# A change to a kernel

A Trainium2 kernel in Tile. Each change is traced through the code before it is run; then its result is given, and at the end why.

## The inputs

From the reference program:

~~~python
D_MODEL = 2048
BATCH = 1
SEQ = 256
DEPTH = 2
N_MIXERS = 2
EPS = 1e-6
DA_HEADS = 8
DA_HEAD_DIM = 128
DA_V_DIM = 2 * DA_HEAD_DIM
DA_QK_WIDTH = DA_HEADS * 2 * DA_HEAD_DIM
DA_V_WIDTH = DA_HEADS * DA_V_DIM
ROPE_THETA = 500000.0
ROPE_DIM = DA_HEAD_DIM // 4
Q_BLOCK = 128
SSM_D_INNER = 2 * D_MODEL
SSM_HEAD_DIM = 64
SSM_HEADS = SSM_D_INNER // SSM_HEAD_DIM
SSM_GROUPS = 8
SSM_HPG = SSM_HEADS // SSM_GROUPS
SSM_D_STATE = 128
SSM_CONV = 4
SSM_CHUNK = 128
SSM_CONV_DIM = SSM_D_INNER + 2 * SSM_GROUPS * SSM_D_STATE
SSM_IN_DIM = SSM_D_INNER + SSM_CONV_DIM + SSM_HEADS
D_FF = 4 * D_MODEL
N_ATTN_LAYERS = (DEPTH + 1) // 2
N_SSM_LAYERS = DEPTH // 2
kernel_name = "hybrid_diffattn_mamba2_sqrelu"
_drawn_inputs = setup_inputs
def setup_inputs(seed: int = 0) -> dict:
    key = jax.random.key(seed)
    ks = jax.random.split(key, 20)
    f32 = jnp.float32
    nrm = lambda k, shape, scale: jax.random.normal(k, shape, f32) * scale
    dt0 = jnp.exp(jax.random.uniform(ks[11], (N_SSM_LAYERS, SSM_HEADS), f32, math.log(1e-3), math.log(1e-1)))
    return {
        "x": nrm(ks[0], (BATCH, SEQ, D_MODEL), 1.0),
        "mixer_norm": 1.0 + nrm(ks[1], (DEPTH, D_MODEL), 0.02),
        "mlp_norm": 1.0 + nrm(ks[2], (DEPTH, D_MODEL), 0.02),
        "attn_w_qkv": nrm(ks[3], (N_ATTN_LAYERS, D_MODEL, 2 * DA_QK_WIDTH + DA_V_WIDTH), D_MODEL ** -0.5),
        "attn_q_norm": 1.0 + nrm(ks[4], (N_ATTN_LAYERS, DA_HEAD_DIM), 0.02),
        "attn_k_norm": 1.0 + nrm(ks[5], (N_ATTN_LAYERS, DA_HEAD_DIM), 0.02),
        "attn_lambda": nrm(ks[6], (N_ATTN_LAYERS, 4, DA_HEAD_DIM), 0.1),
        "attn_subln": 1.0 + nrm(ks[7], (N_ATTN_LAYERS, DA_V_DIM), 0.02),
        "attn_w_o": nrm(ks[8], (N_ATTN_LAYERS, DA_V_WIDTH, D_MODEL), DA_V_WIDTH ** -0.5),
        "ssm_w_in": nrm(ks[9], (N_SSM_LAYERS, D_MODEL, SSM_IN_DIM), D_MODEL ** -0.5),
        "ssm_conv_w": nrm(ks[10], (N_SSM_LAYERS, SSM_CONV, SSM_CONV_DIM), SSM_CONV ** -0.5),
        "ssm_conv_b": nrm(ks[12], (N_SSM_LAYERS, SSM_CONV_DIM), 0.02),
        "ssm_dt_bias": dt0 + jnp.log(-jnp.expm1(-dt0)),
        "ssm_a_log": jnp.log(jax.random.uniform(ks[13], (N_SSM_LAYERS, SSM_HEADS), f32, 1.0, 16.0)),
        "ssm_d": 1.0 + nrm(ks[14], (N_SSM_LAYERS, SSM_HEADS), 0.02),
        "ssm_norm": 1.0 + nrm(ks[15], (N_SSM_LAYERS, SSM_D_INNER), 0.02),
        "ssm_w_out": nrm(ks[16], (N_SSM_LAYERS, SSM_D_INNER, D_MODEL), SSM_D_INNER ** -0.5),
        "mlp_w1": nrm(ks[17], (DEPTH, D_MODEL, D_FF), D_MODEL ** -0.5),
        "mlp_w2": nrm(ks[18], (DEPTH, D_FF, D_MODEL), D_FF ** -0.5),
    }
def setup_inputs(seed=0):
    import zlib
    import numpy as np
    out = dict(_drawn_inputs(seed))
    spreads = {}
    factors = {'attn_q_norm': 3.415,
     'attn_k_norm': 3.028,
     'attn_subln': 3.479,
     'ssm_conv_b': 4.205,
     'ssm_d': 8.0,
     'ssm_norm': 5.602}
    for name, (base, spread) in spreads.items():
        noise = np.random.default_rng([zlib.crc32(name.encode()), seed]).standard_normal(out[name].shape)
        drawn = base * np.exp(spread * noise) if base else spread * noise
        out[name] = __import__('jax').numpy.asarray(drawn.astype(out[name].dtype))
    for name, factor in factors.items():
        out[name] = (out[name] * factor).astype(out[name].dtype)
    return out
~~~

## The kernel

This version passes the check below.

~~~python
import math
from collections import deque
from contextlib import ExitStack
import numpy as np
import concourse.bass as bass
import concourse.tile as tile
from concourse import mybir
from concourse.masks import make_identity
from concourse._compat import with_exitstack
F32 = mybir.dt.float32
F32R = mybir.dt.float32r
BF16 = mybir.dt.bfloat16
AF = mybir.ActivationFunctionType
ALU = mybir.AluOpType
AX = mybir.AxisListType
PSUM = bass.MemoryType.PSUM
P = 128
T = 256
D = 2048
KT = D // P
NH = 8
HD = 128
FF = 8192
EPS = 1e-6
LAM_INIT = 0.8 - 0.6 * math.exp(-0.3 * 0)
ROPE_DIM = 32
ROPE_THETA = 500000.0
NG = 8
HPG = 8
SP = 64
MASKED = -1.0e30
C_MIX0, C_MLP0, C_MIX1, C_MLP1 = 0, 16, 32, 48
C_QG, C_KG, C_LAM, C_SUB = 64, 65, 66, 70
C_CW = 72
C_CB = C_CW + 48 * 4
C_DTB = C_CB + 48
C_ALOG = C_DTB + 1
C_SN = C_ALOG + 1
C_DS = C_SN + 32
NPAR = C_DS + 32
def bc(ap, n):
    return ap.unsqueeze(1).broadcast_to([ap.shape[0], n, ap.shape[1]])
def bc_in(ap, n):
    return ap.unsqueeze(2).broadcast_to([ap.shape[0], ap.shape[1], n])
class Side:
    def __init__(self):
        self.queues = (deque(), deque())
    def add(self, gen, slow=False):
        self.queues[slow].append(gen)
    def tick(self):
        for q in self.queues:
            while q:
                try:
                    next(q[0])
                    break
                except StopIteration:
                    q.popleft()
    def drain(self):
        while any(self.queues):
            self.tick()
def wait(n):
    for _ in range(n):
        yield
@with_exitstack
def trunk_kernel(ctx: ExitStack, tc: tile.TileContext, x, par, rope, qkv, wo, w10, w20, win, wdt, wout, w11, w21, out):
    nc = tc.nc
    V, S, G, PE = nc.vector, nc.scalar, nc.gpsimd, nc.tensor
    const = ctx.enter_context(tc.tile_pool(name="const", bufs=1))
    actp = ctx.enter_context(tc.tile_pool(name="actp", bufs=1))
    wp = ctx.enter_context(tc.tile_pool(name="wp", bufs=1))
    ps_mm = ctx.enter_context(tc.tile_pool(name="ps_mm", bufs=3, space=PSUM))
    ps_ax = ctx.enter_context(tc.tile_pool(name="ps_ax", bufs=3, space=PSUM))
    ps_2b = ctx.enter_context(tc.tile_pool(name="ps_2b", bufs=1, space=PSUM))
    S.preload_act_table_set("natural_log_exp_and_others")
    pa = const.tile([P, NPAR], F32, name="pa")
    nc.scalar.dma_start(out=pa, in_=par)
    ident = const.tile([P, P], F32, name="ident")
    make_identity(nc, ident)
    ones_r = const.tile([P, P], F32R, name="ones_r")
    V.memset(ones_r.bitcast(F32), 1.0)
    ones = ones_r.bitcast(F32)
    tri = const.tile([P, P], F32, name="tri")
    G.affine_select(out=tri, in_=ones, pattern=[[1, P]], compare_op=ALU.is_ge, fill=0.0, base=0, channel_multiplier=-1)
    eps_c = const.tile([P, 1], F32, name="eps_c")
    V.memset(eps_c, EPS)
    def aux():
        return ps_ax.tile([P, 512], F32, tag="aux", bufs=2, name="aux")
    def aux1():
        return ps_ax.tile([P, 512], F32, tag="aux1", bufs=1, name="aux1")
    def split(src, t):
        S.copy(out=t[:, 0, :], in_=src)
        V.tensor_tensor(out=t[:, 1, :], in0=src, in1=t[:, 0, :].bitcast(F32), op=ALU.subtract)
    def sums(out, t):
        for i in range(2):
            PE.matmul(out, lhsT=ones_r, rhs=t[:, i, :], start=(i == 0), stop=(i == 1))
    side = Side()
    h = [const.tile([P, 2, T], F32, name=f"h{j}") for j in range(KT // 2)]
    sqacc = const.tile([P, 2, T], F32, name="sqacc")
    def sub_block(raw, acts, acc, start, stop):
        wh = wp.tile([P, 1024], F32R, tag="wh", bufs=5, name="wh")
        wl = wp.tile([P, 1024], F32R, tag="wl", bufs=4, name="wl")
        S.copy(out=wh, in_=raw)
        V.tensor_tensor(out=wl, in0=raw, in1=wh.bitcast(F32), op=ALU.subtract)
        for k, (hi, lo) in enumerate(acts):
            w = wh[:, k * P:(k + 1) * P]
            PE.matmul(acc, lhsT=w, rhs=hi, start=(start and k == 0), stop=False)
            PE.matmul(acc, lhsT=w, rhs=lo, start=False, stop=False)
            if k % 4 == 3:
                side.tick()
        for k, (hi, lo) in enumerate(acts):
            PE.matmul(acc, lhsT=wl[:, k * P:(k + 1) * P], rhs=hi, start=False, stop=(stop and k == 7))
        side.tick()
    def load(src):
        raws = []
        for s in range(2):
            raw = wp.tile([P, 1024], F32, tag="raw", bufs=5, name="raw")
            nc.sync.dma_start(out=raw, in_=src[:, s * 1024:(s + 1) * 1024])
            raws.append(raw)
        return raws
    def block(src, acts, acc):
        raw = load(src)
        for s in range(2):
            sub_block(raw[s], acts[8 * s:8 * s + 8], acc, s == 0, s == 1)
    def pair(src, b, acts):
        pp = ps_mm.tile([P, 2, T], F32, tag="mm", name="pp")
        for t in range(2):
            block(src[b + t], acts, pp[:, t, :])
        return pp
    def half_pair(src, acts):
        pp = ps_mm.tile([P, 2, T], F32, tag="mm", name="pp")
        raw = load(src)
        for t in range(2):
            sub_block(raw[t], acts, pp[:, t, :], True, True)
        return pp
    def act_pair():
        t = actp.tile([P, 2, 2, T], F32R, tag="act", bufs=16, name="act")
        return t, [(t[:, j, 0, :], t[:, j, 1, :]) for j in range(2)]
    def split_pair(src):
        t, parts = act_pair()
        S.copy(out=t[:, :, 0, :], in_=src)
        V.tensor_tensor(out=t[:, :, 1, :], in0=src, in1=t[:, :, 0, :].bitcast(F32), op=ALU.subtract)
        return parts
    def norm_input(j, gain):
        if j == 0:
            S.activation(sqacc, h[j], AF.Square)
        else:
            sq = const.tile([P, 2, T], F32, tag="nsq", bufs=1, name="nsq")
            S.activation(sq, h[j], AF.Square)
            G.tensor_tensor(out=sqacc, in0=sqacc, in1=sq, op=ALU.add)
        t, parts = act_pair()
        for i in range(2):
            g = pa[:, gain + 2 * j + i:gain + 2 * j + i + 1]
            S.activation(t[:, i, 0, :], h[j][:, i, :], AF.Identity, scale=g)
            V.scalar_tensor_tensor(out=t[:, i, 1, :], in0=h[j][:, i, :], scalar=g, in1=t[:, i, 0, :].bitcast(F32),
                                   op0=ALU.mult, op1=ALU.subtract)
        return parts
    def rsqrt(pool, t, n, tag, bufs=1):
        y = pool.tile([P, n], F32, tag=tag + "y", bufs=bufs, name="rs_y")
        c = pool.tile([P, n], F32, tag=tag + "c", bufs=bufs, name="rs_c")
        S.activation(y, t, AF.Ln)
        S.activation(y, y, AF.Exp, scale=-0.5)
        S.activation(c, y, AF.Square)
        V.scalar_tensor_tensor(out=c, in0=c, scalar=-0.5, in1=t, op0=ALU.mult, op1=ALU.mult)
        V.scalar_tensor_tensor(out=c, in0=c, scalar=1.5, in1=y, op0=ALU.add, op1=ALU.mult)
        return c
    mean = const.tile([P, T], F32, name="mean")
    rstd = const.tile([P, T], F32, name="rstd")
    def norm_stats():
        V.tensor_tensor(out=mean, in0=sqacc[:, 0, :], in1=sqacc[:, 1, :], op=ALU.add)
        parts = const.tile([P, 2, T], F32R, tag="nsq", bufs=1, name="nss")
        split(mean, parts)
        yield from wait(2)
        ss = aux()
        sums(ss[:, 0:T], parts)
        yield
        V.tensor_scalar(out=mean, in0=ss[:, 0:T], scalar1=1.0 / D, scalar2=EPS, op0=ALU.mult, op1=ALU.add)
        c = rsqrt(const, mean, T, "n")
        V.tensor_copy(out=rstd, in_=c)
        yield
    def residual(pp, j):
        V.tensor_tensor(out=h[j], in0=pp, in1=h[j], op=ALU.add)
    xs = []
    for j in range(KT // 2):
        nc.sync.dma_start(out=h[j], in_=x[j])
        xs += norm_input(j, C_MIX0)
    with tc.tile_pool(name="att", bufs=1) as ap:
        ident_b = ap.tile([P, P], BF16, name="ident_b")
        V.tensor_copy(out=ident_b, in_=ident)
        mask_f = ap.tile([P, P], F32, name="mask_f")
        V.memset(mask_f, 0.0)
        G.affine_select(out=mask_f, in_=mask_f, pattern=[[-1, P]], compare_op=ALU.is_ge, fill=MASKED, base=0, channel_multiplier=1)
        mask_b = ap.tile([P, P], BF16, name="mask_b")
        V.tensor_copy(out=mask_b, in_=mask_f)
        rp = ap.tile([ROPE_DIM, 2, T], F32, name="rp")
        nc.scalar.dma_start(out=rp, in_=rope)
        qg = ap.tile([P, 1], F32, name="qg")
        V.tensor_scalar_mul(qg, pa[:, C_QG:C_QG + 1], HD ** -0.5)
        kg = pa[:, C_KG:C_KG + 1]
        gsub = ap.tile([P, 2], F32, name="gsub")
        V.tensor_scalar_mul(gsub, pa[:, C_SUB:C_SUB + 2], 1.0 - LAM_INIT)
        epsm = ap.tile([P, T], F32, name="epsm")
        rtok = ap.tile([P, 2], F32, name="rtok")
        neglam = ap.tile([P, 1], F32, name="neglam")
        def setup():
            yield from norm_stats()
            V.tensor_scalar_mul(epsm, mean, EPS)
            yield
            rt = aux()
            for t in range(2):
                PE.matmul(rt[:, t:t + 1], lhsT=rstd[:, t * P:(t + 1) * P], rhs=ident[:, 0:1], start=True, stop=True)
            V.tensor_copy(out=rtok, in_=rt[:, 0:2])
            yield
            lp = ap.tile([P, 2], F32, name="lp")
            V.tensor_tensor(out=lp, in0=pa[:, C_LAM:C_LAM + 4:2], in1=pa[:, C_LAM + 1:C_LAM + 4:2], op=ALU.mult)
            ls = aux()
            PE.matmul(ls[:, 0:2], lhsT=ones, rhs=lp, start=True, stop=True)
            le = ap.tile([P, 2], F32, name="le")
            S.activation(le, ls[:, 0:2], AF.Exp)
            V.scalar_tensor_tensor(out=neglam, in0=le[:, 1:2], scalar=-LAM_INIT, in1=le[:, 0:1], op0=ALU.add, op1=ALU.subtract)
            yield
        def qk_norm(pp, g, dst):
            sq = ap.tile([P, 2 * T], F32, tag="qt", bufs=2, name="sq")
            S.activation(sq, pp.rearrange("p a b -> p (a b)"), AF.Square)
            yield
            parts = ap.tile([P, 2, 2 * T], F32R, tag="sqr", bufs=1, name="sqr")
            split(sq, parts)
            yield from wait(2)
            ss = aux1()
            sums(ss, parts)
            yield
            t = ap.tile([P, 2, T], F32, tag="qt", bufs=2, name="qt")
            V.scalar_tensor_tensor(out=t, in0=ss.rearrange("p (a b) -> p a b", a=2), scalar=1.0 / HD, in1=bc(epsm, 2),
                                   op0=ALU.mult, op1=ALU.add)
            y = rsqrt(ap, t.rearrange("p a b -> p (a b)"), 2 * T, "sq", 1)
            yield
            V.scalar_tensor_tensor(out=dst, in0=pp, scalar=g, in1=y.rearrange("p (a b) -> p a b", a=2),
                                   op0=ALU.mult, op1=ALU.mult)
            yield
        def qk_work(pk, qkn, st):
            yield from qk_norm(pk, kg, qkn[:, 2:4, :])
            sh = ap.tile([ROPE_DIM, 4, T], F32, tag="sh", bufs=1, name="sh")
            r = qkn[0:ROPE_DIM]
            V.stream_shuffle(sh, r, mask=[(i + 16) % 32 for i in range(32)])
            yield
            V.tensor_tensor(out=r, in0=r, in1=bc(rp[:, 0, :], 4), op=ALU.mult)
            yield
            V.tensor_tensor(out=sh, in0=sh, in1=bc(rp[:, 1, :], 4), op=ALU.mult)
            yield
            V.tensor_tensor(out=r, in0=r, in1=sh, op=ALU.add)
            yield
            st.append(True)
        def av_work(hd, pv, qkn, st, parts_out):
            vt = ap.tile([P, 2, T], F32, tag="vt", bufs=1, name="vt")
            S.copy(out=vt, in_=pv)
            yield from wait(2)
            pvt = aux().rearrange("p (a b c) -> p a b c", a=2, b=2)
            for tb in range(2):
                for dv in range(2):
                    PE.transpose(pvt[:, tb, dv, :], vt[:, dv, tb * P:(tb + 1) * P], ident)
            v = ap.tile([P, 2, T], F32, tag="v", bufs=2, name="v")
            for tb in range(2):
                S.activation(v[:, tb, :], pvt[:, tb].rearrange("p a b -> p (a b)"), AF.Identity, scale=rtok[:, tb:tb + 1])
            yield
            while not st:
                yield
            yield
            sc = ps_2b.tile([P, 2, 512], F32, tag="two", name="sc")
            for c in range(2):
                for o, qb, kb in ((0, 0, 0), (P, 1, 0), (2 * P, 1, 1)):
                    PE.matmul(sc[:, c, o:o + P], lhsT=qkn[:, c, qb * P:(qb + 1) * P], rhs=qkn[:, 2 + c, kb * P:(kb + 1) * P],
                              start=True, stop=(qb != kb))
                    if qb == kb:
                        PE.matmul(sc[:, c, o:o + P], lhsT=ident_b, rhs=mask_b, start=False, stop=True)
                yield
            nm = ap.tile([P, 2, 2], F32, tag="nm", bufs=2, name="nm")
            es = ap.tile([P, 2, 2], F32, tag="es", bufs=2, name="es")
            regs = (slice(0, P), slice(P, 3 * P))
            for qb in range(2):
                V.tensor_reduce(out=nm[:, qb, :], in_=sc[:, :, regs[qb]], axis=AX.X, op=ALU.max, negate=True)
            yield
            p = ap.tile([P, 2, 3 * P], F32, tag="p", bufs=1, name="p")
            for qb in range(2):
                for c in range(2):
                    S.activation(p[:, c, regs[qb]], sc[:, c, regs[qb]], AF.Exp, bias=nm[:, qb, c:c + 1],
                                 accum_out=es[:, qb, c:c + 1])
                yield
            V.reciprocal(out=es, in_=es)
            V.tensor_scalar_mul(es[:, :, 1:2], es[:, :, 1:2], neglam)
            a = ap.tile([P, 3 * P], F32, tag="a", bufs=1, name="a")
            for qb in range(2):
                V.tensor_scalar_mul(p[:, 1, regs[qb]], p[:, 1, regs[qb]], es[:, qb, 1:2])
                V.scalar_tensor_tensor(out=a[:, regs[qb]], in0=p[:, 0, regs[qb]], scalar=es[:, qb, 0:1], in1=p[:, 1, regs[qb]],
                                       op0=ALU.mult, op1=ALU.add)
            yield from wait(3)
            pat = aux()
            for i in range(3):
                PE.transpose(pat[:, i * P:(i + 1) * P], a[:, i * P:(i + 1) * P], ident)
            at = ap.tile([P, 3 * P], F32, tag="at", bufs=1, name="at")
            S.copy(out=at, in_=pat[:, 0:3 * P])
            yield from wait(2)
            po = aux().rearrange("p (a b) -> p a b", a=2)
            for dv in range(2):
                PE.matmul(po[:, dv, 0:P], lhsT=v[:, 0, dv * P:(dv + 1) * P], rhs=at[:, 0:P], start=True, stop=True)
                PE.matmul(po[:, dv, P:T], lhsT=v[:, 0, dv * P:(dv + 1) * P], rhs=at[:, P:2 * P], start=True, stop=False)
                PE.matmul(po[:, dv, P:T], lhsT=v[:, 1, dv * P:(dv + 1) * P], rhs=at[:, 2 * P:3 * P], start=False, stop=True)
                yield
            sq = ap.tile([P, 2, T], F32, tag="on", bufs=1, name="sqo")
            S.activation(sq, po, AF.Square)
            V.tensor_tensor(out=sq[:, 0, :], in0=sq[:, 0, :], in1=sq[:, 1, :], op=ALU.add)
            yield
            parts = ap.tile([P, 2, T], F32R, tag="sor", bufs=1, name="sor")
            split(sq[:, 0, :], parts)
            yield from wait(3)
            ss = aux()
            sums(ss[:, 0:T], parts)
            yield
            t = ap.tile([P, T], F32, tag="ot", bufs=1, name="ot")
            V.tensor_scalar(out=t, in0=ss[:, 0:T], scalar1=1.0 / T, scalar2=EPS, op0=ALU.mult, op1=ALU.add)
            y = rsqrt(ap, t, T, "so", 1)
            yield
            on = ap.tile([P, 2, T], F32, tag="on", bufs=1, name="on")
            for dv in range(2):
                V.scalar_tensor_tensor(out=on[:, dv, :], in0=po[:, dv, :], scalar=gsub[:, dv:dv + 1], in1=y, op0=ALU.mult, op1=ALU.mult)
            yield
            parts_out[hd] = split_pair(on)
        side.add(setup())
        heads = {}
        for hd in range(NH):
            pq = pair(qkv, 6 * hd, xs)
            qkn = ap.tile([P, 4, T], F32, tag="qkn", bufs=2, name="qkn")
            side.add(qk_norm(pq, qg, qkn[:, 0:2, :]))
            pk = pair(qkv, 6 * hd + 2, xs)
            st = []
            side.add(qk_work(pk, qkn, st))
            pv = pair(qkv, 6 * hd + 4, xs)
            side.add(av_work(hd, pv, qkn, st, heads), slow=True)
        for j in range(KT // 2):
            residual(half_pair(wo[j], sum((heads[i] for i in range(4)), [])), j)
        side.drain()
        xs = []
        for j in range(KT // 2):
            residual(half_pair(wo[8 + j], sum((heads[i] for i in range(4, 8)), [])), j)
            xs += norm_input(j, C_MLP0)
    def mlp(xs, w1, w2, pool, after):
        side.add(norm_stats())
        for q in range(4):
            hid = []
            for j in range(8):
                pp = pair(w1, 16 * q + 2 * j, xs)
                r = pool.tile([P, 2, T], F32, tag="relu", bufs=2, name="relu")
                V.scalar_tensor_tensor(out=r, in0=pp, scalar=0.0, in1=bc(rstd, 2), op0=ALU.max, op1=ALU.mult)
                S.activation(r, r, AF.Square)
                hid += split_pair(r)
            for j in range(8):
                pp = pair(w2, 16 * q + 2 * j, hid)
                residual(pp, j)
                if q == 3:
                    after(j)
    xs_next = []
    with tc.tile_pool(name="mlp0", bufs=1) as mp:
        mlp(xs, w10, w20, mp, lambda j: xs_next.extend(norm_input(j, C_MIX1)))
    xs = xs_next
    with tc.tile_pool(name="ssm", bufs=1) as sp:
        dram_a = tc.dram_tile([64, T], F32, name="dram_a")
        rstdh = sp.tile([P, T], F32, name="rstdh")
        cwb = sp.tile([P, 48 * 5], F32, name="cwb")
        V.tensor_scalar_mul(cwb, pa[:, C_CW:C_CW + 48 * 5], 0.5)
        sgn = sp.tile([P, 1], F32, name="sgn")
        V.memset(sgn[0:64], 1.0)
        S.activation(sgn[64:P], pa[64:P, C_ALOG:C_ALOG + 1], AF.Exp)
        V.tensor_scalar_mul(sgn[64:P], sgn[64:P], -1.0)
        dtok = sp.tile([P, 2, P], F32, name="dtok")
        nega = sp.tile([P, 2, 64], F32, name="nega")
        dtde = sp.tile([P, 64], F32, name="dtde")
        us = [sp.tile([P, 2, T + 3], F32, name=f"u{i}") for i in range(2)]
        for u in us:
            V.memset(u[:, :, 0:3], 0.0)
        def dt_work(pp):
            V.tensor_scalar_mul(rstdh, rstd, 0.5)
            tmp = sp.tile([P, 4, T], F32, tag="xdt", bufs=1, name="tmp")
            v, e, z, s = (tmp[:, i, :] for i in range(4))
            V.tensor_tensor(out=v, in0=pp[:, 0, :], in1=rstd, op=ALU.mult)
            V.tensor_scalar_add(v, v, pa[:, C_DTB:C_DTB + 1])
            V.scalar_tensor_tensor(out=e, in0=v, scalar=-1.0, in1=v, op0=ALU.mult, op1=ALU.min)
            S.activation(e, e, AF.Exp)
            yield
            V.tensor_scalar_add(z, e, 2.0)
            V.reciprocal(out=z, in_=z)
            V.tensor_tensor(out=z, in0=z, in1=e, op=ALU.mult)
            V.tensor_tensor(out=e, in0=z, in1=z, op=ALU.mult)
            yield
            V.tensor_scalar(out=s, in0=e, scalar1=2.0 / 17.0, scalar2=2.0 / 15.0, op0=ALU.mult, op1=ALU.add)
            V.tensor_tensor(out=s, in0=s, in1=e, op=ALU.mult)
            for k in (13, 11, 9, 7, 5, 3):
                V.scalar_tensor_tensor(out=s, in0=s, scalar=2.0 / k, in1=e, op0=ALU.add, op1=ALU.mult)
            V.scalar_tensor_tensor(out=s, in0=s, scalar=2.0, in1=z, op0=ALU.add, op1=ALU.mult)
            V.scalar_tensor_tensor(out=v, in0=v, scalar=0.0, in1=s, op0=ALU.max, op1=ALU.add)
            V.tensor_scalar_mul(v, v, sgn)
            yield
            yield from wait(6)
            pt = aux()
            for c in range(2):
                PE.transpose(pt[:, c * P:(c + 1) * P], v[:, c * P:(c + 1) * P], ident)
            V.tensor_copy(out=dtok, in_=pt[:, 0:T].rearrange("p (c f) -> p c f", c=2))
            yield from wait(2)
            pc = aux()
            for c in range(2):
                PE.matmul(pc[:, 64 * c:64 * c + 64], lhsT=tri, rhs=dtok[:, c, 64:P], start=True, stop=True)
            PE.matmul(pc[:, P:P + 64], lhsT=ones, rhs=dtok[:, 0, 64:P], start=True, stop=True)
            V.tensor_scalar_mul(nega, pc[:, 0:P].rearrange("p (c f) -> p c f", c=2), -1.0)
            V.tensor_tensor(out=dtde, in0=pc[:, P:P + 64], in1=nega[:, 0, :], op=ALU.add)
            S.activation(dtde, dtde, AF.Exp)
            V.tensor_tensor(out=dtde, in0=dtde, in1=dtok[:, 0, 0:64], op=ALU.mult)
            yield
            pr = aux()
            for c in range(2):
                PE.matmul(pr[0:64, c * P:(c + 1) * P], lhsT=dtok[:, c, 64:P], rhs=tri, start=True, stop=True)
            ar = z[0:64]
            V.tensor_copy(out=ar, in_=pr[0:64, 0:T])
            nc.scalar.dma_start(out=dram_a, in_=ar)
            yield
        def conv_work(u, t0, dst, st):
            y = sp.tile([P, 2, T], F32, tag="cy", bufs=2, name="cy")
            for i in range(2):
                w = 4 * (t0 + i)
                S.activation(y[:, i, :], u[:, i, 3:3 + T], AF.Identity, scale=cwb[:, w + 3:w + 4], bias=cwb[:, 192 + t0 + i:193 + t0 + i])
                for k in (2, 1, 0):
                    V.scalar_tensor_tensor(out=y[:, i, :], in0=u[:, i, k:k + T], scalar=cwb[:, w + k:w + k + 1], in1=y[:, i, :],
                                           op0=ALU.mult, op1=ALU.add)
                    yield
            S.activation(dst, y, AF.Tanh)
            V.scalar_tensor_tensor(out=dst, in0=dst, scalar=1.0, in1=y, op0=ALU.add, op1=ALU.mult)
            yield
            st["conv"] += 1
        def gate(pp):
            z = sp.tile([P, 2, T], F32, tag="cy", bufs=2, name="zz")
            g = sp.tile([P, 2, T], F32, tag="gz", bufs=2, name="gz")
            V.tensor_tensor(out=z, in0=pp, in1=bc(rstdh, 2), op=ALU.mult)
            S.activation(g, z, AF.Tanh)
            V.scalar_tensor_tensor(out=g, in0=g, scalar=1.0, in1=z, op0=ALU.add, op1=ALU.mult)
            return g
        def ssd_work(g, st, parts_out):
            def spread(half):
                h0 = HPG * g + 4 * half
                ab = sp.tile([P, 4, T], F32, tag="ab", bufs=2, name="ab")
                nc.scalar.dma_start(out=ab, in_=dram_a[h0:h0 + 4, :].partition_broadcast(P))
                return ab
            while st["conv"] < 3:
                yield
            abs_ = [spread(0)]
            yield
            bcm, xss = st["bc"], st["x"]
            bt, ct = bcm[:, 0, :], bcm[:, 1, :]
            pcb = aux()
            for c in range(2):
                cs = slice(c * P, (c + 1) * P)
                PE.matmul(pcb[:, cs], lhsT=bt[:, cs], rhs=ct[:, cs], start=True, stop=True)
            PE.transpose(pcb[:, 2 * P:3 * P], bt[:, 0:P], ident)
            cb = sp.tile([P, 3 * P], F32, tag="cb", bufs=1, name="cb")
            V.tensor_tensor(out=cb[:, 0:2 * P].rearrange("p (a b) -> p a b", a=2), in0=pcb[:, 0:2 * P].rearrange("p (a b) -> p a b", a=2),
                            in1=bc(tri, 2), op=ALU.mult)
            S.copy(out=cb[:, 2 * P:3 * P], in_=pcb[:, 2 * P:3 * P])
            yield
            xdt = sp.tile([P, 2, HPG, SP], F32, tag="xdt", bufs=1, name="xdt")
            xde = sp.tile([P, HPG, SP], F32, tag="xde", bufs=1, name="xde")
            hs = slice(HPG * g, HPG * g + HPG)
            for c in range(2):
                px = aux()
                for t in range(4):
                    PE.transpose(px[:, t * P:(t + 1) * P], xss[t // 2][:, t % 2, c * P:(c + 1) * P], ident)
                pxv = px.rearrange("p (h d) -> p h d", h=HPG)
                V.tensor_tensor(out=xdt[:, c], in0=pxv, in1=bc_in(dtok[:, c, hs], SP), op=ALU.mult)
                if c == 0:
                    V.tensor_tensor(out=xde, in0=pxv, in1=bc_in(dtde[:, hs], SP), op=ALU.mult)
                yield
            abs_.append(spread(1))
            yield from wait(2)
            pst = aux()
            PE.matmul(pst, lhsT=cb[:, 2 * P:3 * P], rhs=xde.rearrange("p h d -> p (h d)"), start=True, stop=True)
            stt = sp.tile([P, HPG, SP], F32, tag="stt", bufs=1, name="stt")
            S.copy(out=stt, in_=pst.rearrange("p (h d) -> p h d", h=HPG))
            yield
            ygs = []
            for half in range(2):
                h0 = HPG * g + 4 * half
                ab = abs_[half]
                ms = []
                for c in range(2):
                    m = sp.tile([P, 4, P], F32, tag="m", bufs=3, name="m")
                    for i in range(4):
                        V.tensor_scalar(out=m[:, i, :], in0=ab[:, i, c * P:(c + 1) * P], scalar1=nega[:, c, h0 + i:h0 + i + 1],
                                        scalar2=0.0, op0=ALU.add, op1=ALU.min)
                    S.activation(m, m, AF.Exp)
                    yield
                    V.tensor_tensor(out=m, in0=m, in1=bc(cb[:, c * P:(c + 1) * P], 4), op=ALU.mult)
                    ms.append(m)
                    yield
                ce = sp.tile([P, 4, P], F32, tag="ce", bufs=1, name="ce")
                S.activation(ce, ab[:, :, P:T], AF.Exp)
                V.tensor_tensor(out=ce, in0=ce, in1=bc(ct[:, P:T], 4), op=ALU.mult)
                yield from wait(2)
                py = aux1().rearrange("p (a b) -> p a b", a=2)
                for i in range(4):
                    hd = 4 * half + i
                    o = py[64 * (i % 2):64 * (i % 2) + 64, i // 2, :]
                    PE.matmul(o[:, 0:P], lhsT=xdt[:, 0, hd, :], rhs=ms[0][:, i, :], start=True, stop=True)
                    PE.matmul(o[:, P:T], lhsT=xdt[:, 1, hd, :], rhs=ms[1][:, i, :], start=True, stop=False)
                    PE.matmul(o[:, P:T], lhsT=stt[:, hd, :], rhs=ce[:, i, :], start=False, stop=True)
                    yield
                yg = sp.tile([P, 2, T], F32, tag="yg", bufs=2, name="yg")
                for i in range(2):
                    col = C_DS + 4 * g + 2 * half + i
                    V.scalar_tensor_tensor(out=yg[:, i, :], in0=xss[half][:, i, :], scalar=pa[:, col:col + 1], in1=py[:, i, :],
                                           op0=ALU.mult, op1=ALU.add)
                yield
                while len(st["z"]) <= half:
                    yield
                V.tensor_tensor(out=yg, in0=yg, in1=st["z"][half], op=ALU.mult)
                ygs.append(yg)
                yield
            sq = [sp.tile([P, 2, T], F32, tag="m", bufs=3, name="ysq") for _ in range(2)]
            for i in range(2):
                S.activation(sq[i], ygs[i], AF.Square)
            yield
            V.tensor_tensor(out=sq[0], in0=sq[0], in1=sq[1], op=ALU.add)
            V.tensor_tensor(out=sq[0][:, 0, :], in0=sq[0][:, 0, :], in1=sq[0][:, 1, :], op=ALU.add)
            yield
            parts = sp.tile([P, 2, T], F32R, tag="m", bufs=3, name="ysr")
            split(sq[0][:, 0, :], parts)
            yield from wait(3)
            ss = aux()
            sums(ss[:, 0:T], parts)
            yield
            t = sp.tile([P, T], F32, tag="yt", bufs=1, name="yt")
            V.tensor_scalar(out=t, in0=ss[:, 0:T], scalar1=1.0 / 512.0, scalar2=EPS, op0=ALU.mult, op1=ALU.add)
            yield
            y = rsqrt(sp, t, T, "y")
            yield
            parts = []
            for half in range(2):
                for i in range(2):
                    col = C_SN + 4 * g + 2 * half + i
                    V.scalar_tensor_tensor(out=ygs[half][:, i, :], in0=ygs[half][:, i, :], scalar=pa[:, col:col + 1], in1=y,
                                           op0=ALU.mult, op1=ALU.mult)
                yield
                parts += split_pair(ygs[half])
                yield
            parts_out[g] = parts
        ys = {}
        pp = ps_mm.tile([P, 2, T], F32, tag="mm", name="pp")
        side.add(norm_stats())
        block(wdt[0], xs, pp[:, 0, :])
        side.drain()
        side.add(dt_work(pp))
        xs_next = []
        def in_group(g):
            st = {"x": [], "z": [], "conv": 0}
            for i in range(5):
                pp = pair(win, 10 * g + 2 * i, xs)
                if i < 3:
                    u = us[(3 * g + i) % 2]
                    V.tensor_tensor(out=u[:, :, 3:3 + T], in0=pp, in1=bc(rstd, 2), op=ALU.mult)
                    if i == 0:
                        dst = sp.tile([P, 2, T], F32, tag="bc", bufs=2, name="bc")
                        st["bc"] = dst
                    else:
                        dst = sp.tile([P, 2, T], F32, tag="xss", bufs=4, name="xss")
                        st["x"].append(dst)
                    side.add(conv_work(u, 6 * g + 2 * i, dst, st))
                    if i == 2:
                        side.add(ssd_work(g, st, ys), slow=True)
                else:
                    st["z"].append(gate(pp))
        def out_part(q, last):
            acts = ys[2 * q] + ys[2 * q + 1]
            for j in range(KT // 2):
                residual(half_pair(wout[8 * q + j], acts), j)
                if last:
                    xs_next.extend(norm_input(j, C_MLP1))
        for g in (0, 1, 2):
            in_group(g)
        out_part(0, False)
        for g in (3, 4):
            in_group(g)
        out_part(1, False)
        for g in (5, 6, 7):
            in_group(g)
        out_part(2, False)
        side.drain()
        out_part(3, True)
    xs = xs_next
    with tc.tile_pool(name="mlp1", bufs=1) as mp:
        mlp(xs, w11, w21, mp, lambda j: nc.sync.dma_start(out=out[j], in_=h[j]))
def _blocks(w, order=None):
    k, n = w.shape[0] // P, w.shape[1] // P
    b = w.reshape(k, P, n, P).transpose(2, 1, 0, 3)
    if order is not None:
        b = b[order]
    return np.ascontiguousarray(b).reshape(-1, P, k * P)
def _halves(w):
    m = w.shape[0] // (8 * P)
    b = w.reshape(m, 8, P, 8, 2, P).transpose(0, 3, 2, 4, 1, 5)
    return np.ascontiguousarray(b).reshape(m * 8, P, 2048)
def _quarters(w):
    b = w.reshape(4, 16, P, 16, P).transpose(0, 3, 2, 1, 4)
    return np.ascontiguousarray(b).reshape(64, P, 2048)
def _cols(v):
    return v.reshape(-1, P).T
def kernel(**inputs):
    import concourse.bacc as _bacc
    from concourse.bass_utils import run_bass_kernel_spmd as _run
    a = {k: np.asarray(v) for k, v in inputs.items()}
    f32 = np.float32
    x = np.ascontiguousarray(a["x"].reshape(T, 8, 2, P).transpose(1, 3, 2, 0))
    order, conv = [], []
    for g in range(NG):
        order += [64 + g, 72 + g] + [32 + 4 * g + i for i in range(4)] + [4 * g + i for i in range(4)]
        conv += [32 + g, 40 + g] + [4 * g + i for i in range(4)]
    w_in = a["ssm_w_in"][0]
    win = _blocks(w_in[:, :10240], order)
    wdt = _blocks(np.concatenate([w_in[:, 10240:], w_in[:, 10240:]], axis=1))
    qorder = []
    for hd in range(NH):
        qorder += [2 * hd, 2 * hd + 1, 16 + 2 * hd, 17 + 2 * hd, 32 + 2 * hd, 33 + 2 * hd]
    qkv = _blocks(a["attn_w_qkv"][0], qorder)
    cw = a["ssm_conv_w"][0].reshape(4, 48, P)[:, conv].transpose(2, 1, 0).reshape(P, 192)
    cb = a["ssm_conv_b"][0].reshape(48, P)[conv].T
    twice = lambda v: np.concatenate([v, v]).reshape(P, 1)
    par = np.concatenate(
        [
            _cols(a["mixer_norm"][0]), _cols(a["mlp_norm"][0]), _cols(a["mixer_norm"][1]), _cols(a["mlp_norm"][1]),
            a["attn_q_norm"][0].reshape(P, 1), a["attn_k_norm"][0].reshape(P, 1), a["attn_lambda"][0].T,
            _cols(a["attn_subln"][0]), cw, cb, twice(a["ssm_dt_bias"][0]), twice(a["ssm_a_log"][0]),
            _cols(a["ssm_norm"][0]), _cols(np.repeat(a["ssm_d"][0], SP)),
        ],
        axis=1,
    )
    par = np.ascontiguousarray(par)
    assert par.shape == (P, NPAR)
    inv = np.power(f32(ROPE_THETA), -np.arange(0, ROPE_DIM, 2, dtype=f32) / f32(ROPE_DIM))
    ang = np.arange(T, dtype=f32)[:, None] * inv[None, :]
    cos, sin = np.cos(ang).T, np.sin(ang).T
    rope = np.ascontiguousarray(np.stack([np.concatenate([cos, cos]), np.concatenate([-sin, sin])], axis=1).astype(f32))
    args = {
        "x": x, "par": par, "rope": rope, "qkv": qkv, "wo": _halves(a["attn_w_o"][0]),
        "w10": _blocks(a["mlp_w1"][0]), "w20": _quarters(a["mlp_w2"][0]), "win": win, "wdt": wdt,
        "wout": _halves(a["ssm_w_out"][0]), "w11": _blocks(a["mlp_w1"][1]), "w21": _quarters(a["mlp_w2"][1]),
    }
    nc = _bacc.Bacc("TRN2", target_bir_lowering=False, num_devices=1)
    aps, arrays = {}, {}
    for name, v in args.items():
        arrays[f"in_{name}"] = v
        aps[name] = nc.dram_tensor(f"in_{name}", v.shape, mybir.dt.from_np(v.dtype), kind="ExternalInput").ap()
    aps["out"] = nc.dram_tensor("out_0", (8, P, 2, T), F32, kind="ExternalOutput").ap()
    with tile.TileContext(nc) as tc:
        trunk_kernel(tc, **aps)
    r = _run(nc, [arrays], core_ids=[0])
    got = r.results[0]["out_0"]
    return np.ascontiguousarray(got.transpose(3, 0, 2, 1)).reshape(1, T, D)
~~~

## The check

Each version is built for the chip and then run in the instruction-level simulator with its race detector on. The run must end, and the outputs must be finite and agree with the reference within bounds. A version can fail by a data race, a semaphore race, a deadlock, NaN or inf, wrong values, a read of memory that it has not written, or a refusal by the build. The simulator fills memory that was never written with NaN and refuses most reads of bytes that still belong to an earlier tile. Tile gives a tile its slot at its first write; tiles of one tag take their slots in the order in which the code first writes them, while other ready work may be reordered; a deadlock over slots is found when the kernel is built. The race detector takes semaphore waits and drains, with what follows from them, as order. Queue order serves between TensorE's matmuls and transposes, except in the row-tile case below; on another engine it does not order a compute instruction's write after an earlier compute instruction's read, whatever the distance. It also counts as data races, when nothing orders them, two engines on one PSUM bank and 32-partition quadrant, reads included; two matmuls from different row tiles of one tiling mode into one bank and quadrant; and two Pool instructions in which different Q7 cores both read or both write the same 16 partitions, the cores being counted from each operand's start partition. A wait on an engine's compute instruction covers its earlier compute instructions. Most reads of SBUF or PSUM bytes last written under another tensor's name are refused, padding included.

## Change 1, to the kernel above

~~~diff
--- before.py
+++ after.py
@@ -68,9 +68,8 @@
     const = ctx.enter_context(tc.tile_pool(name="const", bufs=1))
     actp = ctx.enter_context(tc.tile_pool(name="actp", bufs=1))
     wp = ctx.enter_context(tc.tile_pool(name="wp", bufs=1))
-    ps_mm = ctx.enter_context(tc.tile_pool(name="ps_mm", bufs=3, space=PSUM))
+    ps_mm = ctx.enter_context(tc.tile_pool(name="ps_mm", bufs=2, space=PSUM))
     ps_ax = ctx.enter_context(tc.tile_pool(name="ps_ax", bufs=3, space=PSUM))
-    ps_2b = ctx.enter_context(tc.tile_pool(name="ps_2b", bufs=1, space=PSUM))
     S.preload_act_table_set("natural_log_exp_and_others")
     pa = const.tile([P, NPAR], F32, name="pa")
     nc.scalar.dma_start(out=pa, in_=par)
@@ -84,7 +83,7 @@
     eps_c = const.tile([P, 1], F32, name="eps_c")
     V.memset(eps_c, EPS)
     def aux():
-        return ps_ax.tile([P, 512], F32, tag="aux", bufs=2, name="aux")
+        return ps_ax.tile([P, 512], F32, tag="aux", bufs=3, name="aux")
     def aux1():
         return ps_ax.tile([P, 512], F32, tag="aux1", bufs=1, name="aux1")
     def split(src, t):
@@ -101,14 +100,12 @@
         wl = wp.tile([P, 1024], F32R, tag="wl", bufs=4, name="wl")
         S.copy(out=wh, in_=raw)
         V.tensor_tensor(out=wl, in0=raw, in1=wh.bitcast(F32), op=ALU.subtract)
-        for k, (hi, lo) in enumerate(acts):
-            w = wh[:, k * P:(k + 1) * P]
-            PE.matmul(acc, lhsT=w, rhs=hi, start=(start and k == 0), stop=False)
-            PE.matmul(acc, lhsT=w, rhs=lo, start=False, stop=False)
+        for k, act in enumerate(acts):
+            PE.matmul(acc, lhsT=wh[:, k * P:(k + 1) * P], rhs=act, start=(start and k == 0), stop=False)
             if k % 4 == 3:
                 side.tick()
-        for k, (hi, lo) in enumerate(acts):
-            PE.matmul(acc, lhsT=wl[:, k * P:(k + 1) * P], rhs=hi, start=False, stop=(stop and k == 7))
+        for k, act in enumerate(acts):
+            PE.matmul(acc[:, 0, :], lhsT=wl[:, k * P:(k + 1) * P], rhs=act[:, 0, :], start=False, stop=(stop and k == 7))
         side.tick()
     def load(src):
         raws = []
@@ -122,19 +119,19 @@
         for s in range(2):
             sub_block(raw[s], acts[8 * s:8 * s + 8], acc, s == 0, s == 1)
     def pair(src, b, acts):
-        pp = ps_mm.tile([P, 2, T], F32, tag="mm", name="pp")
+        pp = ps_mm.tile([P, 2, 2, T], F32, tag="mm", name="pp")
         for t in range(2):
-            block(src[b + t], acts, pp[:, t, :])
+            block(src[b + t], acts, pp[:, t])
         return pp
     def half_pair(src, acts):
-        pp = ps_mm.tile([P, 2, T], F32, tag="mm", name="pp")
+        pp = ps_mm.tile([P, 2, 2, T], F32, tag="mm", name="pp")
         raw = load(src)
         for t in range(2):
-            sub_block(raw[t], acts, pp[:, t, :], True, True)
+            sub_block(raw[t], acts, pp[:, t], True, True)
         return pp
     def act_pair():
         t = actp.tile([P, 2, 2, T], F32R, tag="act", bufs=16, name="act")
-        return t, [(t[:, j, 0, :], t[:, j, 1, :]) for j in range(2)]
+        return t, [t[:, j] for j in range(2)]
     def split_pair(src):
         t, parts = act_pair()
         S.copy(out=t[:, :, 0, :], in_=src)
@@ -169,7 +166,7 @@
         V.tensor_tensor(out=mean, in0=sqacc[:, 0, :], in1=sqacc[:, 1, :], op=ALU.add)
         parts = const.tile([P, 2, T], F32R, tag="nsq", bufs=1, name="nss")
         split(mean, parts)
-        yield from wait(2)
+        yield from wait(4)
         ss = aux()
         sums(ss[:, 0:T], parts)
         yield
@@ -177,8 +174,11 @@
         c = rsqrt(const, mean, T, "n")
         V.tensor_copy(out=rstd, in_=c)
         yield
+    def total(out, pp):
+        V.tensor_tensor(out=out, in0=pp[:, :, 0, :], in1=pp[:, :, 1, :], op=ALU.add)
     def residual(pp, j):
-        V.tensor_tensor(out=h[j], in0=pp, in1=h[j], op=ALU.add)
+        for i in range(2):
+            V.tensor_tensor(out=h[j], in0=pp[:, :, i, :], in1=h[j], op=ALU.add)
     xs = []
     for j in range(KT // 2):
         nc.sync.dma_start(out=h[j], in_=x[j])
@@ -219,8 +219,10 @@
             V.scalar_tensor_tensor(out=neglam, in0=le[:, 1:2], scalar=-LAM_INIT, in1=le[:, 0:1], op0=ALU.add, op1=ALU.subtract)
             yield
         def qk_norm(pp, g, dst):
+            total(dst, pp)
+            yield
             sq = ap.tile([P, 2 * T], F32, tag="qt", bufs=2, name="sq")
-            S.activation(sq, pp.rearrange("p a b -> p (a b)"), AF.Square)
+            S.activation(sq, dst.rearrange("p a b -> p (a b)"), AF.Square)
             yield
             parts = ap.tile([P, 2, 2 * T], F32R, tag="sqr", bufs=1, name="sqr")
             split(sq, parts)
@@ -233,7 +235,7 @@
                                    op0=ALU.mult, op1=ALU.add)
             y = rsqrt(ap, t.rearrange("p a b -> p (a b)"), 2 * T, "sq", 1)
             yield
-            V.scalar_tensor_tensor(out=dst, in0=pp, scalar=g, in1=y.rearrange("p (a b) -> p a b", a=2),
+            V.scalar_tensor_tensor(out=dst, in0=dst, scalar=g, in1=y.rearrange("p (a b) -> p a b", a=2),
                                    op0=ALU.mult, op1=ALU.mult)
             yield
         def qk_work(pk, qkn, st):
@@ -251,7 +253,7 @@
             st.append(True)
         def av_work(hd, pv, qkn, st, parts_out):
             vt = ap.tile([P, 2, T], F32, tag="vt", bufs=1, name="vt")
-            S.copy(out=vt, in_=pv)
+            total(vt, pv)
             yield from wait(2)
             pvt = aux().rearrange("p (a b c) -> p a b c", a=2, b=2)
             for tb in range(2):
@@ -263,25 +265,26 @@
             yield
             while not st:
                 yield
-            yield
-            sc = ps_2b.tile([P, 2, 512], F32, tag="two", name="sc")
-            for c in range(2):
-                for o, qb, kb in ((0, 0, 0), (P, 1, 0), (2 * P, 1, 1)):
-                    PE.matmul(sc[:, c, o:o + P], lhsT=qkn[:, c, qb * P:(qb + 1) * P], rhs=qkn[:, 2 + c, kb * P:(kb + 1) * P],
-                              start=True, stop=(qb != kb))
-                    if qb == kb:
-                        PE.matmul(sc[:, c, o:o + P], lhsT=ident_b, rhs=mask_b, start=False, stop=True)
-                yield
+            yield from wait(3)
             nm = ap.tile([P, 2, 2], F32, tag="nm", bufs=2, name="nm")
             es = ap.tile([P, 2, 2], F32, tag="es", bufs=2, name="es")
             regs = (slice(0, P), slice(P, 3 * P))
-            for qb in range(2):
-                V.tensor_reduce(out=nm[:, qb, :], in_=sc[:, :, regs[qb]], axis=AX.X, op=ALU.max, negate=True)
-            yield
+            scs = []
+            for c in range(2):
+                sc = aux()
+                for o, qb, kb in ((0, 0, 0), (P, 1, 0), (2 * P, 1, 1)):
+                    PE.matmul(sc[:, o:o + P], lhsT=qkn[:, c, qb * P:(qb + 1) * P], rhs=qkn[:, 2 + c, kb * P:(kb + 1) * P],
+                              start=True, stop=(qb != kb))
+                    if qb == kb:
+                        PE.matmul(sc[:, o:o + P], lhsT=ident_b, rhs=mask_b, start=False, stop=True)
+                for qb in range(2):
+                    V.tensor_reduce(out=nm[:, qb, c:c + 1], in_=sc[:, regs[qb]], axis=AX.X, op=ALU.max, negate=True)
+                scs.append(sc)
+                yield
             p = ap.tile([P, 2, 3 * P], F32, tag="p", bufs=1, name="p")
-            for qb in range(2):
-                for c in range(2):
-                    S.activation(p[:, c, regs[qb]], sc[:, c, regs[qb]], AF.Exp, bias=nm[:, qb, c:c + 1],
+            for c in range(2):
+                for qb in range(2):
+                    S.activation(p[:, c, regs[qb]], scs[c][:, regs[qb]], AF.Exp, bias=nm[:, qb, c:c + 1],
                                  accum_out=es[:, qb, c:c + 1])
                 yield
             V.reciprocal(out=es, in_=es)
@@ -348,7 +351,8 @@
             for j in range(8):
                 pp = pair(w1, 16 * q + 2 * j, xs)
                 r = pool.tile([P, 2, T], F32, tag="relu", bufs=2, name="relu")
-                V.scalar_tensor_tensor(out=r, in0=pp, scalar=0.0, in1=bc(rstd, 2), op0=ALU.max, op1=ALU.mult)
+                total(r, pp)
+                V.scalar_tensor_tensor(out=r, in0=r, scalar=0.0, in1=bc(rstd, 2), op0=ALU.max, op1=ALU.mult)
                 S.activation(r, r, AF.Square)
                 hid += split_pair(r)
             for j in range(8):
@@ -379,7 +383,8 @@
             V.tensor_scalar_mul(rstdh, rstd, 0.5)
             tmp = sp.tile([P, 4, T], F32, tag="xdt", bufs=1, name="tmp")
             v, e, z, s = (tmp[:, i, :] for i in range(4))
-            V.tensor_tensor(out=v, in0=pp[:, 0, :], in1=rstd, op=ALU.mult)
+            V.tensor_tensor(out=v, in0=pp[:, 0, 0, :], in1=pp[:, 0, 1, :], op=ALU.add)
+            V.tensor_tensor(out=v, in0=v, in1=rstd, op=ALU.mult)
             V.tensor_scalar_add(v, v, pa[:, C_DTB:C_DTB + 1])
             V.scalar_tensor_tensor(out=e, in0=v, scalar=-1.0, in1=v, op0=ALU.mult, op1=ALU.min)
             S.activation(e, e, AF.Exp)
@@ -397,7 +402,7 @@
             V.scalar_tensor_tensor(out=v, in0=v, scalar=0.0, in1=s, op0=ALU.max, op1=ALU.add)
             V.tensor_scalar_mul(v, v, sgn)
             yield
-            yield from wait(6)
+            yield from wait(9)
             pt = aux()
             for c in range(2):
                 PE.transpose(pt[:, c * P:(c + 1) * P], v[:, c * P:(c + 1) * P], ident)
@@ -435,7 +440,8 @@
         def gate(pp):
             z = sp.tile([P, 2, T], F32, tag="cy", bufs=2, name="zz")
             g = sp.tile([P, 2, T], F32, tag="gz", bufs=2, name="gz")
-            V.tensor_tensor(out=z, in0=pp, in1=bc(rstdh, 2), op=ALU.mult)
+            total(z, pp)
+            V.tensor_tensor(out=z, in0=z, in1=bc(rstdh, 2), op=ALU.mult)
             S.activation(g, z, AF.Tanh)
             V.scalar_tensor_tensor(out=g, in0=g, scalar=1.0, in1=z, op0=ALU.add, op1=ALU.mult)
             return g
@@ -474,7 +480,7 @@
                     V.tensor_tensor(out=xde, in0=pxv, in1=bc_in(dtde[:, hs], SP), op=ALU.mult)
                 yield
             abs_.append(spread(1))
-            yield from wait(2)
+            yield from wait(4)
             pst = aux()
             PE.matmul(pst, lhsT=cb[:, 2 * P:3 * P], rhs=xde.rearrange("p h d -> p (h d)"), start=True, stop=True)
             stt = sp.tile([P, HPG, SP], F32, tag="stt", bufs=1, name="stt")
@@ -547,9 +553,9 @@
                 yield
             parts_out[g] = parts
         ys = {}
-        pp = ps_mm.tile([P, 2, T], F32, tag="mm", name="pp")
+        pp = ps_mm.tile([P, 2, 2, T], F32, tag="mm", name="pp")
         side.add(norm_stats())
-        block(wdt[0], xs, pp[:, 0, :])
+        block(wdt[0], xs, pp[:, 0])
         side.drain()
         side.add(dt_work(pp))
         xs_next = []
@@ -559,7 +565,9 @@
                 pp = pair(win, 10 * g + 2 * i, xs)
                 if i < 3:
                     u = us[(3 * g + i) % 2]
-                    V.tensor_tensor(out=u[:, :, 3:3 + T], in0=pp, in1=bc(rstd, 2), op=ALU.mult)
+                    ui = u[:, :, 3:3 + T]
+                    total(ui, pp)
+                    V.tensor_tensor(out=ui, in0=ui, in1=bc(rstd, 2), op=ALU.mult)
                     if i == 0:
                         dst = sp.tile([P, 2, T], F32, tag="bc", bufs=2, name="bc")
                         st["bc"] = dst
~~~

### Trace

1. The hunks, in order.
- The pools: `ps_mm` drops from 3 to 2 buffers, `ps_2b` is removed, and `aux` goes from 2 to 3 buffers.
- `sub_block`: one matmul of `wh` over `rhs=act`, then `wl` into `acc[:, 0, :]`.
- `pair`/`half_pair`: `pp` becomes `[P, 2, 2, T]` and `acc` becomes `pp[:, t]`.
- `act_pair`: the parts become `t[:, j]`.
- `norm_stats`: the wait goes from 2 to 4.
- A new helper `total(out, pp)` adds the two halves; `residual` becomes two adds.
- `qk_norm`: `total(dst, pp)` comes first, and `dst` is used afterwards.
- `av_work`: `vt` comes from `total`, the score tiles come from `aux()`, and the exp loops are swapped.
- `mlp`, `gate` and `in_group` call `total`; `dt_work` adds the halves directly.
- Waits go from 6 to 9 in `dt_work` and from 2 to 4 in `ssd_work`; the `wdt` tile changes shape.

2. PSUM space. One `pp` takes 2·2·256·4 = 4096 bytes, which is two banks. Two buffers make four. `aux` takes three and `aux1` one. The total is 8 of 8 banks, so it fits exactly. No `ps_2b` use remains, because `sc` is now `aux()`.

3. Matmul shapes. `act = t[:, j]` is `[P, 2, T]`, 512 moving columns of F32R. `acc = pp[:, t]` is `[P, 2, T]`, 512 fp32, so it is one bank starting at a bank boundary. The limit is 512, so this is legal. The second loop writes `acc[:, 0, :]` with `act[:, 0, :]`, 256 columns each.

4. Do the written bits work? In `block`, s=0, k=0 has `start=True` over all 512 columns, so the bank's bits clear and are set again. The later matmuls accumulate on both halves, and `wl` accumulates only on half 0. At s=1 `start` is False. In the end half 0 holds wh·hi + wl·hi and half 1 holds wh·lo. The last write to half 1 has `stop=False`. The Trainium skill's PSUM page says that `last_mm` has no observable effect, so the stored sum is complete. `pp[:, 0]` and `pp[:, 1]` lie in different banks, so the start for t=1 does not clear t=0.

5. Do two `mm` slots deadlock? `side.tick` runs 3 times per sub-block, hence 12 per pair. `setup` takes 4 waits plus five further yields and is popped at tick 10 of `pq`. `qk_norm` for q emits its `total` by the first tick of `pk`, so slot 0 has its last reader before `pv` needs it. The k `total` is emitted in the first ticks of `pv`, and the v `total` in the first tick of the next `pq`. Each precedes the first write that takes its slot. Middle heads repeat this with 36 ticks per head against about 25 to 28 for `av_work`, so the slow queue does not fall behind.

6. Does `aux` with three slots cycle? Within a head the order is `pvt`, `sc0`, `sc1`, `pat`, `po`, `ss`. `pat` reuses the slot of `pvt`, whose readers (`v`) are emitted. `po` reuses `sc0` after the exps, `ss` reuses `sc1`, and the next `pvt` reuses `pat` after `S.copy`. The next head's `sc0` follows `on`, the last reader of `po`. Nothing waits on a later allocation.

7. Scores. Each `sc` uses columns 0 to 383 of one bank. The start of a later 128-column block clears the bits of the earlier ones, but those are finished: the block at 0 has its mask added before P starts. `nm[:, qb, c:c+1]` is `[P, 1]` and fully written for both c before the exps; `es` is likewise fully written before `V.reciprocal`. The loop swap changes no index.

8. SSM timing. `dt_work` now takes 16 yields. `conv_work` for pair 0 therefore starts at tick 17 and ends by 23, before the rewrite of `us[0]` after tick 36. `norm_stats` needs 6 steps; the `wdt` block ticks 6 times and `side.drain()` follows. In `mlp` the first pair gives 12 ticks before `rstd` is read. `ssd_work` takes roughly 52 ticks, so group 1, begun near tick 96, ends before tick 180, when `out_part(0)` reads `ys[1]`. `pp[:, 1]` of `wdt` is neither written nor read.

9. Operands of the new adds. `residual` reads `pp[:, :, i, :]` from PSUM and `h[j]` from SBUF: one PSUM input, and the two adds are in order by dependency. `total` differs:
`V.tensor_tensor(out=out, in0=pp[:, :, 0, :], in1=pp[:, :, 1, :], op=ALU.add)`.
Both inputs are the same PSUM tile. Is that legal for VectorE? The skill's PSUM page states that a VectorE instruction may take at most one tensor input from PSUM; with two, the second is read as zeros without an error on the chip. The exception covers pointer scalars and the match pairs, not `tensor_tensor`. `dt_work` breaks the rule too: `in0=pp[:, 0, 0, :], in1=pp[:, 0, 1, :]`.

10. Is the pair ever split over memories? `pp` always comes from `ps_mm`, which has `space=PSUM`. Every `total` call (`qk_norm`, `av_work`, `mlp`, `gate`, `in_group`) passes such a tile, so the illegal form is traced at the first head. Other Vector instructions that read PSUM pair it with SBUF: `pcb` with `tri`, `pc` with `nega`, `pxv` with `bc_in(dtok...)`.

11. What follows from it? If a builder check enforces the operand rule, the version is refused before any run. If nothing checks it and the zeros are modelled, wh·lo vanishes from q, k, v, the hidden layer and the SSM inputs, leaving a finite rounding-size error. If neither is modelled, the sums are right. The printed lines do not show the builder's check.

12. Weighing. Space, slots, written bits and tick counts all close. The one fault is the two-PSUM-input add, present on every schedule and met when the instruction is built. A refusal is the likeliest outcome, ahead of a pass in a simulator that reads both inputs and of wrong values from the lost low parts.

Verdict before the run: the build refuses it (chance of passing: 27 in 100).

### Result

The version was refused by the build.

~~~text
AssertionError: tensor_tensor: in0 and in1 cannot both be in PSUM; an instruction reads at most one non-scalar input from PSUM (copy one to SBUF first)
  line 106, in sub_block: side.tick()
  line 54, in tick: next(q[0])
  line 222, in qk_norm: total(dst, pp)
  line 178, in total: V.tensor_tensor(out=out, in0=pp[:, :, 0, :], in1=pp[:, :, 1, :], op=ALU.add)
~~~

## Trying a fix

Step 9 found it: `in0` and `in1` in the message are the two halves of `pp` at line 178, in `total`, first reached from `qk_norm`. `dt_work` holds the same slip. A repair can put one half in SBUF before each add.

~~~diff
--- before.py
+++ after.py
@@ -176,5 +176,6 @@
         yield
     def total(out, pp):
-        V.tensor_tensor(out=out, in0=pp[:, :, 0, :], in1=pp[:, :, 1, :], op=ALU.add)
+        V.tensor_copy(out=out, in_=pp[:, :, 0, :])
+        V.tensor_tensor(out=out, in0=pp[:, :, 1, :], in1=out, op=ALU.add)
     def residual(pp, j):
         for i in range(2):
@@ -384,5 +385,6 @@
             tmp = sp.tile([P, 4, T], F32, tag="xdt", bufs=1, name="tmp")
             v, e, z, s = (tmp[:, i, :] for i in range(4))
-            V.tensor_tensor(out=v, in0=pp[:, 0, 0, :], in1=pp[:, 0, 1, :], op=ALU.add)
+            V.tensor_copy(out=v, in_=pp[:, 0, 0, :])
+            V.tensor_tensor(out=v, in0=pp[:, 0, 1, :], in1=v, op=ALU.add)
             V.tensor_tensor(out=v, in0=v, in1=rstd, op=ALU.mult)
             V.tensor_scalar_add(v, v, pa[:, C_DTB:C_DTB + 1])
~~~

Each add now reads one PSUM half and one SBUF tile that the copy just filled, the form `residual` already has. No tile, yield or slot is added, and both readers of `pp` stay in the same step. What the refusal may have hidden remains: the low half's last matmul carries `stop=False`, and the tick margins of two `mm` slots are unproved. Both look sound from the code, so a pass is likely. Chance of passing: 77 in 100.

The patched version passed the check.

The run confirms the repair in the simulator; the patched version was not run on a chip. It cures the fault: each add takes one half from PSUM and the other from SBUF, and the result is still the full sum. It gives up the single-instruction addition in both places, and keeps the rest of the change. The `stop=False` low half and two `mm` slots, doubted in the forecast, got through; no run tested either alone.

## Why change 1 failed

The rule that decides the case is that a VectorE instruction reads at most one tensor input from PSUM. The build asserts it, and the Trainium skill's PSUM page states the same limit. In the first kernel the low and high products accumulated in the same PSUM columns, so the whole sum was complete there and no add of two PSUM parts existed. `residual` stayed legal after the change because its other input, `h[j]`, is in SBUF.

On a chip. The build refuses this version, so no program exists and nothing reaches a chip.

The trace in hindsight. Step 9 decided it by setting the line in `total` against the one-PSUM-input rule, and step 10 rightly put the first occurrence at the first head. The recounts in steps 2, 5 and 8 hold: 8 banks, 12 ticks per pair, and 16 yields in `dt_work`.

Step 11 left the builder's check open, because it is not in the printed lines; the message settles that it exists. Its other two branches, zeros modelled or not modelled, were not run. The passing run agrees with step 4 that the low half needs no matmul of its own with `stop=True`.

To carry over. When a change splits a matmul result into two PSUM parts that are added afterwards, check each VectorE instruction that reads them for two tensor inputs from PSUM; one of the two has to be in SBUF first. A pointer scalar does not count as a tensor input.
